# A change to a kernel

A Trainium2 kernel in raw Bass. Each change is traced through the code before it is run; then its result is given, and at the end why.

## The inputs

From the reference program:

~~~python
D_MODEL = 1024
BATCH = 1
SEQ = 512
DEPTH = 2
CHUNK = 64
N_META = 16
N_HEADS = 8
N_KV_HEADS = 2
HEAD_DIM = 128
KV_GROUP = N_HEADS // N_KV_HEADS
ATTN_WIDTH = N_HEADS * HEAD_DIM
IDX_HEADS = 8
IDX_DIM = 64
TOPK_MAX = 256
Q_BLOCK = 64
ROPE_THETA = 10000.0
RNN_WIDTH = D_MODEL
RNN_BLOCKS = 8
RNN_BLOCK_DIM = RNN_WIDTH // RNN_BLOCKS
RNN_CONV = 4
LRU_C = 8.0
CONV_WIDTH = D_MODEL
CONV_KERNEL = 31
D_FF = -(-8 * D_MODEL // (3 * 256)) * 256
N_BRANCH = 3
NORM_EPS = 1e-6
IN_SPLITS = (
    N_HEADS * HEAD_DIM,
    N_KV_HEADS * HEAD_DIM,
    N_KV_HEADS * HEAD_DIM,
    IDX_HEADS * IDX_DIM,
    IDX_DIM,
    IDX_HEADS,
    RNN_WIDTH,
    RNN_WIDTH,
    2 * CONV_WIDTH,
    N_BRANCH * D_MODEL,
)
IN_WIDTH = sum(IN_SPLITS)
DEPTH_2 = 1
GRID_W = 64
HEAD_DIM_2 = 64
ATTN_W = N_HEADS * HEAD_DIM_2
NA_WIN_H = 8
NA_WIN_W = 16
SSM_W = 512
SSM_GROUP = 16
SSM_GROUPS = SSM_W // SSM_GROUP
SSM_STATE = 64
N_DIR = 2
DT_MIN = 1e-3
DT_MAX = 1e-1
LAMBDA_RE_MAX = -1e-4
def setup_inputs(seed=0):
    out = dict(first_inputs(seed))
    for name, value in second_inputs(seed + 1).items():
        if name != "x":
            out[name + "_2"] = value
    return out
def setup_inputs(seed=0):
    import zlib
    import numpy as np
    out = dict(_drawn_inputs(seed))
    spreads = {}
    factors = {'mix_norm_g': 4.162,
     'q_norm_g': 8.0,
     'k_norm_g': 8.0,
     'rnn_ba': 8.0,
     'rnn_bx': 8.0,
     'conv_dw_b': 4.627,
     'conv_ln_g': 7.586,
     'conv_ln_b': 8.0,
     'ffn_norm_g': 4.947,
     'ffn1_norm_2': 4.015,
     'mix_norm_2': 6.203,
     'na_rpb_2': 64.0,
     'ssm_lam_re_2': 64.0,
     'ssm_lam_im_2': 38.976,
     'ssm_log_dt_2': 41.424,
     'ssm_b_re_2': 55.72,
     'ssm_b_im_2': 55.424,
     'ssm_c_re_2': 55.44,
     'ssm_c_im_2': 55.184,
     'ssm_glu_b_2': 200.0,
     'ffn2_norm_2': 15.692,
     'ple_norm_2': 200.0,
     'ple_w_gate_2': 29.28,
     'p_2': 7.408,
     'ple_w_proj_2': 7.397}
    for name, (base, spread) in spreads.items():
        noise = np.random.default_rng([zlib.crc32(name.encode()), seed]).standard_normal(out[name].shape)
        drawn = base * np.exp(spread * noise) if base else spread * noise
        out[name] = __import__('jax').numpy.asarray(drawn.astype(out[name].dtype))
    for name, factor in factors.items():
        out[name] = (out[name] * factor).astype(out[name].dtype)
    return out
~~~

## The kernel

This version passes the check below. Parts that the changes do not touch are left out, as marked.

~~~python
from contextlib import ExitStack
import numpy as np
import concourse.bass as bass
from concourse import mybir
F32 = mybir.dt.float32
F32R = mybir.dt.float32r
ALU = mybir.AluOpType
ACT = mybir.ActivationFunctionType
AX = mybir.AxisListType
P = 128
D = 1024
KD = D // P
DEPTH = 2
META = 16
SEQ = 512
# ... lines 16 to 19 left out
KV = 2
HD = 128
IXH = 8
# ... lines 23 to 25 left out
CONV = 4
DW = 31
NQT = SEQ // P
# ... lines 29 to 43 left out
NC = SEQ // SC
# ... lines 45 to 47 left out
QT = [NQT + 1, NQT]
# ... lines 49 to 65 left out
        self.b0, self.used, self.tiles, self.per, self.only = block, tuple(used), tiles, per, only
# ... lines 67 to 81 left out
PHASES += [("up2", 2 * KF, 1), ("down2", 8, 3), ("sin2", 4, 1), ("qkv2", 12, 1), ("glu2", 4, 1), ("mg_ssm2", 16, 1, 0),
           ("att2", 4, 0, 1), *ATT_MERGE, ("out2", 8, 1), ("up3", 2 * KF, 1), ("down3", 8, 3), *PLE]
def plan():
    at, block, used = {}, 0, [0, 0, 0]
# ... lines 86 to 98 left out
LAYER_COLS = [("mix_g", 8), ("q_g", 1), ("k_g", 1), ("cw", CONV * 8), ("cb", 8), ("ba", 8), ("bx", 8), ("lam", 8),
# ... lines 100 to 102 left out
    at, n = {}, 0
# ... lines 104 to 108 left out
        at[name] = n
        n += w
    return at, n
def build(nc, A_w, A_par, A_h, A_rope, A_gate, A_natab, A_namask, A_ssm, A_chunk, A_p, A_ident, A_out):
    AT, NBLK = plan()
    SRC = places(AT, NBLK)
    COL, NPAR = columns()
    ROW = T1 * 4
    with ExitStack() as ctx:
        sems = {}
        def sem(name):
            if name not in sems:
                sems[name] = ctx.enter_context(nc.semaphore(name))
            return sems[name]
# ... lines 123 to 147 left out
        def at(name, shape, off, dt=F32):
            n = 4
            for s in shape[1:]:
                n *= s
            assert ARENA + off + n <= END, (name, ARENA + off + n - END)
            return nc.alloc_sbuf_tensor_at(name, shape, dt, offset=ARENA + off), off + (n + 31) // 32 * 32
        o = 0
        q, o = at("q", [P, HEADS, T1], o)
        k, o = at("k", [P, KV, T1], o)
        v, o = at("v", [P, 5, KV * HD], o)
        mask, o = at("mask", [P, NQT, T1], o)
        wi, o = at("wi", [P, NQT, IXH], o)
        merged, end_merged = at("merged", [P, KD, T1], o)
        vT, o1 = at("vT", [P, KV, T1], o)
        rnn_w, o1 = at("rnn_w", [P, 2, 8, P], o1)
        assert o1 <= end_merged
        bhi, o = at("bhi", [P, KD, T1], end_merged, F32R)
        blo, o = at("blo", [P, KD, T1], o, F32R)
        area1 = o
        qi, o = at("qi", [P, 4, T1], o)
        ki, o = at("ki", [P, T1], o)
        rope, area2 = at("rope", [P, 4, T1], o)
        cu, _ = at("cu", [P, KD, T1], area1)
        ghi, _ = at("ghi", [P, KD, T1], area1, F32R)
        cgate, _ = at("cgate", [P, KD, T1], 0)
        glo, _ = at("glo", [P, KD, T1], 0, F32R)
        o = area2
        rx, o = at("rx", [P, T1 + CONV - 1], o)
        ru, o = at("ru", [P, T1], o)
        rr, o = at("rr", [P, T1], o)
        ri, o = at("ri", [P, T1], o)
        rt, o = at("rt", [P, T1], o)
        ra, o = at("ra", [P, T1], o)
        rb, o = at("rb", [P, T1], o)
        rh, o = at("rh", [P, T1], o)
        rg, o = at("rg", [P, T1], o)
        o = area2
        tsq, o = at("tsq", [P, 2, T1], o)
        tqg, o = at("tqg", [P, 2, T1], o)
        tsw, o = at("tsw", [P, 2, T1], o)
# ... lines 188 to 194 stand in the diff
        csq, _ = at("csq", [P, 2, T1], o)
        pts, o = at("pts", [P, 5, P], o)
        cx, o = at("cx", [P, 2, T1 + DW - 1], o)
        sg, o = at("sg", [P, T1], o)
        mt, o = at("mt", [P, T1], o)
        mx, o = at("mx", [P, 4], o)
        nmx, o = at("nmx", [P, 4], o)
        rsum, o = at("rsum", [P, 4], o)
        rrs, o = at("rrs", [P, 4], o)
        cstat, _ = at("cstat", [P, 3, T1], area2)
        o = area2
        fsq, o = at("fsq", [P, 2, T1], o)
        facc, o = at("facc", [P, T1], o)
        ftmp, o = at("ftmp", [P, 2, T1], o)
        fstd, o = at("fstd", [P, T1], o)
        frs, o = at("frs", [P, T1], o)
        o = 0
        ahi, o = at("ahi", [P, KF, T1], o, F32R)
        alo, o = at("alo", [P, KF, T1], o, F32R)
        fsl_place = o
        fsl, o = at("fsl", [P, T1], o)
        fpr, o = at("fpr", [P, T1], o)
        S = SEQ
        o = 0
        attn_hi, o = at("attn_hi", [P, 4, S], o, F32R)
        attn_lo, o = at("attn_lo", [P, 4, S], o, F32R)
        place_of_z = o
        zhi, o = at("zhi", [P, 4, S], o, F32R)
        zlo, o = at("zlo", [P, 4, S], o, F32R)
        place_of_u = o
        uin, o = at("uin", [P, 4, S], o)
        yv, o = at("yv", [P, 4, S], o)
        place_of_q = o
        q2, o = at("q2", [P, 4, S], o)
        k2, o = at("k2", [P, 4, S], o)
        v2, base2 = at("v2", [P, 4, S], o)
        w1s, o = at("w1s", [P, 8, 2, P], 0)
        ap_, o = at("ap_", [P, 2, 8, 4, 32], o)
        assert o <= place_of_z
        st_, o = at("st_", [P, 2, 8, NC + 1], place_of_z)
        w8, o = at("w8", [P, 8, NC], o)
        bb, o = at("bb", [P, 2, 8, 32], o)
        assert o <= place_of_u
        o = base2
        smp, o = at("smp", [P, 3, 32], o)
        sbc, o = at("sbc", [P, 4, 8, 32], o)
        spw, o = at("spw", [P, 20, 32], o)
        lc_r, o = at("lc_r", [P, 32, 5], o)
        lc_i, o = at("lc_i", [P, 32, 5], o)
        lb_r, o = at("lb_r", [P, 32, 4], o)
        lb_i, o = at("lb_i", [P, 32, 4], o)
        chk, o = at("chk", [P, NC], o)
        place_of_reps = o
        reps, o = at("reps", [P, 2, 8, 4, 32], o)
        zz, _ = at("zz", [P, 2, 8, NC], place_of_reps)
        cp_, o = at("cp_", [P, 2, 8, 5, 32], o)
        tm_, o = at("tm_", [P, 4, P], o)
        us, o = at("us", [P, 2, 4, NC], o)
        cs_, o = at("cs_", [P, 2, 8, NC], o)
        m4, o = at("m4", [P, 8, NC], o)
        merged2, o = at("merged2", [P, KD, S], base2)
        natab, o = at("natab", [P, HEADS, NAR, GW], o)
        namask, o = at("namask", [P, GW], o)
        sm2, o = at("sm2", [P, 3, S], place_of_u)
# ... lines 259 to 265 stand in the diff
        mlo, _ = at("mlo", [P, KD, S], place_of_u, F32R)
        o = 0
        psg, o = at("psg", [P, 2, S], o)
        pmt, o = at("pmt", [P, S], o)
        pin, o = at("pin", [P, 2, S], fsl_place)
        plo, o = at("plo", [P, 2, S], fsl_place, F32R)
        phi, o = at("phi", [P, 2, S], o, F32R)
        assert o <= area2
        o = 6 * ROW
        yout, o = at("yout", [P, KD, S], o)
        acc = [ctx.enter_context(nc.psum_tensor(f"acc{i}", [P, 2, 512], F32)) for i in range(2)]
        aux = [ctx.enter_context(nc.psum_tensor(f"aux{i}", [P, 2, 512], F32)) for i in range(2)]
        evac = [sem("acc0_evacuated"), sem("acc1_evacuated")]
        pe_block = sem("pe_block_done")
        def halves(ap2, T):
            return ap2.rearrange("p (a b) -> p a b", a=2)
        def accv(s, T):
            return halves(acc[s][:, 0, :], T) if T == 512 else acc[s][:, :, 0:T // 2]
        def col(name, layer=None, j=0, n=1):
            c = COL[(name, layer)] if layer is not None else COL[name]
            return par[:, c + j:c + j + n]
        def h_ready(eng, phase):
            n = phase.tiles
            for i in (n - 2, n - 1):
                eng.wait_ge(evac[phase.slot(i)], phase.nth(i) + 1)
        def hview(T):
            return h[:, :, T1 - T:T1]
        NORMS = ["mix0", "ffn0", "mix1", "ffn1", "ffn2_1", "mix2", "ffn2_2", "ple2", "final"]
        NORM_G = [("mix_g", 0), ("ffn_g", 0), ("mix_g", 1), ("ffn_g", 1), ("ffn1_g", None), ("mix2_g", None),
                  ("ffn2_g", None), ("ple_g", None), ("final_g", None)]
        NORM_AFTER = [None, "out0", "down0", "out1", "down1", "down2", "out2", "down3", "ple2"]
        NORM_T = [T1] * 3 + [SEQ] * 6
        block = ctx.enter_context(nc.Block())
        @block.sync
        def _(sp):
            for b in range(NBLK):
# ... lines 302 to 309 left out
        def _(pool):
            pool.wait_ge(sem("consts_set"), 3)
            def split(b, r, n):
# ... lines 313 to 319 left out
                pool.tensor_tensor(lo, w, hi.bitcast(F32), ALU.subtract).then_inc(sem("w_split"), 1)
# ... lines 321 to 325 left out
        def _(pe):
# ... lines 327 to 341 left out
            def tile(ph, i, rhs, T, nk=KD, m=0, step=0, each=None):
                s = ph.slot(i)
                n = ph.nth(i) + m * (step // 2)
                if ph.nth(i):
                    pe.wait_ge(evac[s], n)
                for c in range(ph.per):
                    b = ph.block(i) + c
                    pe.wait_ge(sem("w_split"), b + 1 + m * (step * ph.per))
                    k0, kk = cuts(nk, ph.per)[c]
                    if each is None:
                        products(s, b % 2, k0, kk, rhs, T, c == 0, c == ph.per - 1).then_inc(pe_block, 1)
                        continue
                    ready, base = each
                    for j in range(kk):
                        pe.wait_ge(sem(ready), base + k0 + j + 1)
                        p = products(s, b % 2, k0 + j, 1, rhs, T, c == 0 and j == 0, c == ph.per - 1 and j == kk - 1, w0=j)
                    p.then_inc(pe_block, 1)
# ... lines 359 to 369 left out
            def R(hi, lo, T, o=0):
                return lambda j: (hi[:, j, o:o + T], lo[:, j, o:o + T])
# ... lines 372 to 378 left out
            def ffn(i, up, down, T):
                sumsq(i)
                for j in range(2):
                    tile(AT[up], j, R(nhi, nlo, T), T, each=("norm_lo", i * KD) if j == 0 else None)
                with pe.Fori(1, KF) as m:
                    for j in range(2):
                        tile(AT[up], j, R(nhi, nlo, T), T, m=m, step=2)
                for j in range(2):
                    tile(AT[down], j, R(ahi, alo, T), T, nk=KF, each=("ff_lo", FFI[up] * KF + 1) if j == 0 else None)
                with pe.Fori(1, KD // 2) as m:
                    for j in range(2):
                        tile(AT[down], j, R(ahi, alo, T), T, nk=KF, m=m, step=2)
            def proj(l):
                qk, rhs = AT[f"qk{l}"], R(nhi, nlo, T1)
                T, mine = LT[l], R(nhi, nlo, LT[l], LO[l])
# ... lines 394 to 401 left out
                for e in range(10):
                    tile(qk, e, mine if e < 8 else rhs, T if e < 8 else T1,
                         each=("norm_lo", 2 * l * KD) if e == 0 else None)
# ... lines 405 to 422 left out
                for i in range(NQT):
# ... lines 424 to 426 left out
            def index(l):
                pe.wait_ge(sem("qi_done"), 5 * (l + 1))
                pe.wait_ge(sem("wi_copied"), l + 1)
                for i in range(NQT):
                    W = META + P * (i + 1)
                    for hh in range(IXH):
                        it = (l * NQT + i) * IXH + hh
                        if it >= 2:
                            pe.wait_ge(sem("ix_relu"), it - 1)
# ... lines 436 to 441 left out
            def rnn(l):
                ph, rhs = AT[f"rnn{l}"], R(nhi, nlo, T1)
                T, mine = LT[l], R(nhi, nlo, LT[l], LO[l])
                def gates(n):
                    it = l * 8 + n
                    pe.wait_ge(sem("rnn_conv"), 4 * (it + 1))
                    if n == 0:
                        pe.wait_ge(sem("rnn_w_loaded"), 16 * (l + 1))
                        pe.wait_ge(sem("ix_relu"), (l + 1) * NQT * IXH)
# ... lines 451 to 463 left out
            def ln_mean(l):
                for n in range(KD):
# ... lines 466 to 468 left out
                    W = LT[l] // 2
# ... lines 470 to 473 left out
            def ln_square(l):
                for n in range(KD):
                    pe.wait_ge(sem("cv_square"), l * 8 + n + 1)
                    W = LT[l] // 2
# ... lines 478 to 481 left out
            def mix(l):
# ... lines 483 to 486 left out
                def shape(i):
                    return (P, META + i * P, META + (i + 1) * P) if i < NQT else (META, 0, META)
# ... lines 489 to 500 left out
                def turn(j):
                    hh, i = items[j]
                    r, _, W = shape(i)
# ... lines 504 to 510 left out
                def values(j):
                    hh, i = items[j]
                    r, _, W = shape(i)
# ... lines 514 to 518 left out
                    for c, w in ps:
                        out = acc[s][:, 0, i * P:(i + 1) * P] if i < NQT else acc[s][:, 1, 0:META]
# ... lines 521 to 523 left out
                def merge_part(j):
# ... lines 525 to 530 left out
                    rhs = R(bhi, blo, T, o) if i else R(nhi, nlo, T, o)
# ... lines 532 to 555 left out
            def neighbours():
                items = [(hh, i) for hh in range(HEADS) for i in range(NQT)]
# ... lines 558 to 573 left out
                def merge_part(j):
                    i, a, z, end = NA_PARTS[j % NQT]
                    t = 2 * (j // NQT) + i
# ... lines 577 to 582 left out
                    rhs = R(zhi, zlo, S) if i else R(nhi, nlo, S)
# ... lines 584 to 604 left out
            def ssm():
                qkv = lambda i: tile(AT["qkv2"], i, R(nhi, nlo, S), S)
# ... lines 607 to 650 left out
            for l in range(DEPTH):
# ... lines 652 to 654 left out
                for n in range(16):
                    tile(AT[f"conv{l}"], n, R(nhi, nlo, T1), T1)
                rnn(l)
                mix(l)
                T, mine, branch = LT[l], R(nhi, nlo, LT[l], LO[l]), R(bhi, blo, LT[l], LO[l])
                ph = AT[f"mg_att{l}"]
                tile(ph, 0, mine, T)
                tile(ph, 1, branch, T, each=("br_lo", (l * 3 + 1) * KD))
                with pe.Fori(1, KD) as m:
                    tile(ph, 0, mine, T, m=m, step=2)
                    tile(ph, 1, branch, T, m=m, step=2)
                for n in range(KD):
                    if n == GATES_TO_MEAN:
                        ln_mean(l)
                    if n == GATES_TO_SQUARE:
                        ln_square(l)
                    tile(AT[f"conv_gate{l}"], n, mine, T)
                for n in range(KD):
                    tile(AT[f"conv_out{l}"], n, branch, T, each=("br_lo", (l * 3 + 2) * KD) if n == 0 else None)
                merges = R(ghi, glo, T, LO[l])
                for j in range(2):
                    tile(AT[f"out{l}"], j, merges, T, each=("mg_lo", l * KD) if j == 0 else None)
                with pe.Fori(1, KD // 2) as m:
                    for j in range(2):
                        tile(AT[f"out{l}"], j, merges, T, m=m, step=2)
                ffn(2 * l + 1, f"up{l}", f"down{l}", LT[l])
            ffn(4, "up2", "down2", SEQ)
            sumsq(5)
            for i in range(4):
                tile(AT["sin2"], i, R(nhi, nlo, S), S, each=("norm_lo", 5 * KD) if i == 0 else None)
            ssm()
            turn_v2()
            pe.wait_ge(sem("y_lo"), 4)
            for i in range(4):
                tile(AT["glu2"], i, R(zhi, zlo, S), S, nk=4)
            neighbours()
            for i in range(4):
                tile(AT[f"att_gate{2 * i}"], 0, R(nhi, nlo, S), S)
                b = AT[f"att_products{i}"].b0
                pe.wait_ge(sem("w_split"), b + 1)
                if i == 0:
                    pe.wait_ge(evac[1], AT["att2"].nth(3) + 1)
                    pe.wait_ge(sem("na_pt"), HEADS * NQT)
                if i >= 2:
                    pe.wait_ge(sem("att_product"), 2 * (i - 1))
                for e in range(2):
# ... lines 701 to 708 stand in the diff
            sumsq(7)
            pe.wait_ge(sem("p_lo"), 2)
            for half in range(2):
                b = AT[f"ple_products{half}"].b0
                pe.wait_ge(sem("w_split"), b + 1)
                if half:
                    pe.wait_ge(sem("ple_product"), 4)
                for e in (2, 3, 0, 1):
                    if (half, e) == (0, 0):
                        pe.wait_ge(sem("norm_std"), 8)
                    m = short(e, b % 2, 2 * e, 2, R(phi, plo, S))
                m.then_inc(pe_block, 1)
                for i in range(5) if half == 0 else range(5, KD):
                    tile(AT[f"ple_gate{i}"], 0, R(nhi, nlo, S), S, each=("norm_lo", 7 * KD) if i == 0 else None)
            sumsq(8)
        @block.scalar
        def _(act):
            def block_done(b):
                act.wait_ge(pe_block, b)
            def norm(i):
                T = NORM_T[i]
                if i == 0:
                    act.wait_ge(sem("h_loaded"), 16)
                    for j in range(KD):
                        if j >= 2:
                            act.wait_ge(sem("norm_added"), j - 1)
                        act.activation(fsq[:, j % 2, :], h[:, j, :], ACT.Square).then_inc(sem("norm_square"), 1)
                act.wait_ge(sem("norm_summed"), i + 1)
                act.activation(halves(fstd[:, 0:T], T), aux[0][:, :, 0:T // 2], ACT.Sqrt, bias=EPS, scale=1.0 / D)\
                   .then_inc(sem("norm_std"), 1)
                if i == 8:
                    return
                for j in range(KD):
                    act.wait_ge(sem("norm_scaled"), i * KD + j + 1)
                    act.activation(nhi[:, j, 0:T], ftmp[:, j % 2, 0:T], ACT.Copy).then_inc(sem("norm_hi"), 1)
            def ffn(i, up, T):
# ... lines 745 to 747 left out
                with act.Fori(0, KF) as m:
# ... lines 749 to 759 left out
            def squares(i, ph):
                with act.Fori(0, KD // 2) as m:
# ... lines 762 to 766 left out
            def proj(l):
# ... lines 768 to 797 left out
                for e in range(5):
# ... lines 799 to 808 left out
                    else:
                        act.activation(halves(x[0:64], T1), a[0:64], ACT.Copy)
                        act.activation(halves(x[64:128], T1), a[0:64], ACT.Copy)
                        act.activation(halves(wbuf[:, :], T1), a[64:96], ACT.Copy, scale=IXH ** -0.5 * IXD ** -0.5)\
# ... lines 813 to 828 left out
                act.activation(wi[:, :, :], aux[0][:, 1, 0:NQT * 32].rearrange("p (a b) -> p a b", a=NQT)[:, :, 0:IXH],
                               ACT.Copy).then_inc(sem("wi_copied"), 1)
            def index(l):
                for i in range(NQT):
                    W = META + P * (i + 1)
                    for hh in range(IXH):
                        it = (l * NQT + i) * IXH + hh
# ... lines 836 to 839 left out
                        act.activation(tsq[:, hh % 2, 0:W], src, ACT.Relu).then_inc(sem("ix_relu"), 1)
            def rnn(l):
# ... lines 842 to 866 left out
                act.wait_ge(sem("rnn_pad"), l + 1)
                for n in range(8):
# ... lines 869 to 873 left out
                    act.activation(halves(rx[:, CONV - 1:], T1), accv(sx, T1), ACT.Copy).then_inc(evac[sx], 1)
# ... lines 875 to 894 left out
            def mg_att(l):
                ph, T, o = AT[f"mg_att{l}"], LT[l], LO[l]
                with act.Fori(0, KD) as m:
# ... lines 898 to 947 left out
            def mix(l):
# ... lines 949 to 951 left out
                def heads_out(hh):
                    s = ph.slot(hh)
                    m = act.activation(q[:, hh, META:], acc[s][:, 0, :], ACT.Copy)
                    if QT[l] > NQT:
                        m = act.activation(q[:, hh, 0:META], acc[s][:, 1, 0:META], ACT.Copy)
                    m.then_inc(evac[s], 1)
                def exps(j):
                    b = j % 3
                    r, W = (P, META + (items[j][1] + 1) * P) if items[j][1] < NQT else (META, META)
# ... lines 961 to 963 left out
                def turned(j):
# ... lines 965 to 968 left out
                    if i < NQT:
# ... lines 970 to 975 left out
                def share(j):
                    b = j % 3
                    r, W = (P, META + (items[j][1] + 1) * P) if items[j][1] < NQT else (META, META)
# ... lines 979 to 1001 left out
            def neighbours():
                items = [(hh, i) for hh in range(HEADS) for i in range(NQT)]
# ... lines 1004 to 1117 left out
                        block_done(ph.block(3) + 1)
                    act.activation(zhi[:, i], yv[:, i], ACT.Copy).then_inc(sem("z_hi"), 1)
            def square_of(n):
                act.wait_ge(sem("ple_added"), n + 1)
                act.wait_ge(sem("norm_added"), n + 8 * KD)
                act.activation(fsq[:, 0], h[:, n], ACT.Square).then_inc(sem("norm_square"), 1)
            act.dma_start(h[:, :, :], A_h).then_inc(sem("h_loaded"), 16)
            act.dma_start(par[:, :], A_par).then_inc(sem("par_loaded"), 16)
            act.dma_start(ident[:, :], A_ident).then_inc(sem("ident_loaded"), 16)
            for l in range(DEPTH):
                norm(2 * l)
                act.wait_ge(sem("norm_lo"), (2 * l + 1) * KD)
                act.dma_start(rope[:, :, :], A_rope.rearrange("a p n -> p a n")).then_inc(sem("rope_loaded"), 16)
                act.dma_start(rnn_w[:, :, :, :].rearrange("p a b c -> p a (b c)"), A_gate[l].rearrange("a p n -> p a n"))\
                   .then_inc(sem("rnn_w_loaded"), 16)
                proj(l)
                index(l)
                if l == 0:
                    act.wait_ge(sem("lam_abs"), 1)
                    act.activation(prep[:, 1, :], prep[:, 0, :], ACT.Exp, scale=-1.0).then_inc(sem("lam_exp"), 1)
                conv_gates(l)
                act.wait_ge(sem("spc_done"), 1)
                rnn(l)
                mix(l)
                att_split(l)
                mg_att(l)
                squares(2 * l + 1, AT[f"out{l}"])
                ffn(2 * l + 1, f"up{l}", LT[l])
            ffn(4, "up2", SEQ)
            norm(5)
            act.wait_ge(sem("norm_lo"), 6 * KD)
            ssm_parameters()
            ph = AT["sin2"]
            for i in range(4):
                block_done(ph.block(i) + 1)
                act.activation(halves(uin[:, i], S), accv(ph.slot(i), S), ACT.Copy).then_inc(evac[ph.slot(i)], 1)
# ... lines 1154 to 1168 stand in the diff
            for n in range(KD):
                block_done(AT[f"ple_gate{n}"].b0 + 1)
                if n >= 2:
                    act.wait_ge(sem("ple_product"), n - 1)
                act.activation(halves(psg[:, n % 2], S), accv(n % 2, S), ACT.Sigmoid).then_inc(evac[n % 2], 1)
                if n:
                    square_of(n - 1)
            square_of(KD - 1)
            norm(8)
        @block.vector
        def _(dve):
            def block_done(b):
                dve.wait_ge(pe_block, b)
            chain = [0]
            def then(ins):
                chain[0] += 1
                ins.then_inc(sem("dve_step"), 1)
                dve.wait_ge(sem("dve_step"), chain[0])
            def norm(i):
                T = NORM_T[i]
                name, l = NORM_G[i]
                if i == 0:
                    then(dve.memset(facc[:, :], 0.0))
                    for j in range(KD):
                        dve.wait_ge(sem("norm_square"), j + 1)
                        if j:
                            dve.wait_ge(sem("norm_added"), j)
                        dve.tensor_tensor(facc[:, :], facc[:, :], fsq[:, j % 2], ALU.add).then_inc(sem("norm_added"), 1)
                    dve.wait_ge(sem("par_loaded"), 16)
                dve.wait_ge(sem("norm_std"), i + 1)
                then(dve.reciprocal(frs[:, 0:T], fstd[:, 0:T]))
                for j in range(KD):
                    if i < 8:
                        if j >= 2:
                            dve.wait_ge(sem("norm_lo"), i * KD + j - 1)
                        dve.scalar_tensor_tensor(ftmp[:, j % 2, 0:T], hview(T)[:, j], col(name, l, j), frs[:, 0:T],
                                                 ALU.mult, ALU.mult).then_inc(sem("norm_scaled"), 1)
                        dve.wait_ge(sem("norm_hi"), i * KD + j + 1)
                        dve.tensor_tensor(nlo[:, j, 0:T], ftmp[:, j % 2, 0:T], nhi[:, j, 0:T].bitcast(F32), ALU.subtract)\
# ... lines 1208 to 1211 left out
            def ffn(i, up, down, T, scale):
                norm(i)
                ph, f = AT[up], FFI[up]
                with dve.Fori(0, KF) as m:
# ... lines 1216 to 1221 left out
                    dve.tensor_tensor(alo[:, bass.ds(m, 1), 0:T], fpr[:, 0:T].unsqueeze(1),
                                      ahi[:, bass.ds(m, 1), 0:T].bitcast(F32), ALU.subtract).then_inc(sem("ff_lo"), 1)
                if up == "up3":
                    dve.wait_ge(sem("p_hi"), 1)
                    for n in range(2):
                        dve.tensor_tensor(plo[:, n], pin[:, n], phi[:, n].bitcast(F32), ALU.subtract).then_inc(sem("p_lo"), 1)
                add_to_h(AT[down], T, i + 1, scale)
            def add_to_h(ph, T, i, scale=1.0):
                dve.wait_ge(sem("norm_summed"), i)
                dve.memset(facc[:, :], 0.0).then_inc(sem("norm_clear"), 1)
                with dve.Fori(0, KD // 2) as m:
# ... lines 1233 to 1255 left out
                    then(dve.reciprocal(trs[:, 0:T], tstd[:, 0:T]))
                    dst = q[:, e, o:] if e < 8 else k[:, e - 8]
                    dve.tensor_tensor(dst, x, trs[:, 0:T], ALU.mult).then_inc(sem("qk_done"), 1)
                for e in range(5):
                    T, o = (LT[l], LO[l]) if e < 4 else (T1, 0)
                    x, w = tqg[:, e % 2, 0:T], tsw[:, e % 2, 0:T]
                    dve.wait_ge(sem("qi_swap"), l * 5 + e + 1)
                    then(dve.tensor_tensor(x, x, rope[:, 2, o:], ALU.mult))
                    then(dve.tensor_tensor(w, w, rope[:, 3, o:], ALU.mult))
                    dst = qi[:, e, o:] if e < 4 else ki[:, :]
                    dve.tensor_tensor(dst, x, w, ALU.add).then_inc(sem("qi_done"), 1)
            def index(l):
                dve.wait_ge(sem("wi_copied"), l + 1)
                for i in range(NQT):
                    W = META + P * (i + 1)
                    sc = mask[:, i, 0:W]
                    for hh in range(IXH):
                        it = (l * NQT + i) * IXH + hh
                        r, w = tsq[:, hh % 2, 0:W], wi[:, i, hh:hh + 1]
                        dve.wait_ge(sem("ix_relu"), it + 1)
                        if hh == 0:
                            dve.tensor_scalar(sc, r, w, None, ALU.mult).then_inc(sem("ix_acc"), 1)
                        else:
                            dve.wait_ge(sem("ix_acc"), it)
                            dve.scalar_tensor_tensor(sc, r, w, sc, ALU.mult, ALU.add).then_inc(sem("ix_acc"), 1)
                dve.wait_ge(sem("ix_acc"), (l + 1) * NQT * IXH)
            def choose(l, n):
                for i in range(NQT):
                    W = META + P * (i + 1)
                    sc = mask[:, i, 0:W]
                    if n == 0:
                        then(dve.memset(mask[0:CHUNK, i, W - CHUNK:W], BARRED))
                    for _ in range(TOPK // 8 // KD):
                        then(dve.max(top8[:, :], sc))
                        then(dve.match_replace(sc, top8[:, :], sc, CHOSEN))
                    if n == KD - 1:
# ... lines 1292 to 1300 stand in the diff
                    dve.wait_ge(evac[ph.slot(2 * n)], ph.nth(2 * n) + 1)
                    if n:
                        dve.wait_ge(sem("rnn_iu"), it)
                        dve.wait_ge(sem("rnn_gates"), it)
                    for j in range(CONV):
                        t = CONV - 1 - j
                        w = col("cw", l, t * 8 + n)
                        if j == 0:
                            dve.tensor_scalar(ru[:, :], rx[:, t:t + T1], w, col("cb", l, n), ALU.mult, ALU.add)\
                               .then_inc(sem("rnn_conv"), 1)
                        else:
                            dve.wait_ge(sem("rnn_conv"), 4 * it + j)
                            dve.scalar_tensor_tensor(ru[:, :], rx[:, t:t + T1], w, ru[:, :], ALU.mult, ALU.add)\
                               .then_inc(sem("rnn_conv"), 1)
                def rest(n):
                    it = l * 8 + n
                    dve.wait_ge(sem("rnn_i"), it + 1)
                    dve.scalar_tensor_tensor(ri[:, :], ri[:, :], 1.0, ru[:, :], ALU.add, ALU.mult).then_inc(sem("rnn_iu"), 1)
                    if n < 7:
                        taps(n + 1)
                    dve.wait_ge(sem("rnn_t"), it + 1)
                    dve.wait_ge(sem("rnn_a2"), it + 1)
                    dve.scalar_tensor_tensor(rb[:, :], rb[:, :], 1.0, rt[:, :], ALU.add, ALU.mult).then_inc(sem("rnn_m"), 1)
                    dve.wait_ge(sem("rnn_sqrt"), it + 1)
                    dve.wait_ge(sem("rnn_iu"), it + 1)
                    dve.tensor_tensor(rb[:, :], rb[:, :], ri[:, :], ALU.mult).then_inc(sem("rnn_b"), 1)
                    dve.wait_ge(sem("rnn_b"), it + 1)
                    dve.wait_ge(sem("rnn_a"), it + 1)
                    dve.tensor_tensor_scan(rh[:, :], ra[:, :], rb[:, :], 0.0, ALU.mult, ALU.add).then_inc(sem("rnn_scan"), 1)
                    dve.wait_ge(sem("rnn_scan"), it + 1)
                    dve.wait_ge(evac[ph.slot(2 * n + 1)], ph.nth(2 * n + 1) + 1)
                    T, o = LT[l], LO[l]
                    dve.tensor_tensor(rh[:, o:], rh[:, o:], rg[:, 0:T], ALU.mult).then_inc(sem("rnn_out"), 1)
                    dve.wait_ge(sem("br_hi"), (l * 3) * KD + n + 1)
                    dve.tensor_tensor(blo[:, n, o:], rh[:, o:], bhi[:, n, o:].bitcast(F32), ALU.subtract).then_inc(sem("br_lo"), 1)
                taps(0)
                for n in range(8):
# ... lines 1338 to 1343 stand in the diff
                    dve.tensor_tensor(halves(cu[:, n], T1), accv(1, T1), halves(csg[:, :], T1), ALU.mult)\
                       .then_inc(evac[1], 1)
                    choose(l, n)
                dve.sem_inc(sem("mask_done"), 1)
            def conv_taps(l):
                then(dve.memset(cx[:, :, 0:DW - 1], 0.0))
                for n in range(0, KD, 2):
                    done = (l * 8 + n) * DW
                    if n:
                        dve.wait_ge(sem("cv_conv"), done)
                    then(dve.tensor_copy(cx[:, :, DW - 1:], cu[:, n:n + 2]))
                    for j in range(DW):
                        t = DW - 1 - j
                        for z in range(2):
                            w = col("dw", l, t * 8 + n + z)
                            x, y = cx[:, z, t + LO[l]:t + T1], cu[:, n + z, LO[l]:]
                            if j == 0:
                                dve.tensor_scalar(y, x, w, col("db", l, n + z), ALU.mult, ALU.add).then_inc(sem("cv_conv"), 1)
                            else:
                                dve.wait_ge(sem("cv_conv"), done + 2 * j - 1 + z)
                                dve.scalar_tensor_tensor(y, x, w, y, ALU.mult, ALU.add).then_inc(sem("cv_conv"), 1)
                            yield
            def merged_tile(l, ph, i, m, gate, inst):
                T, o = LT[l], LO[l]
                s = ph.slot(i)
                block_done(ph.block(i) + 1)
                dve.wait_ge(sem("mg_add"), (2 * l + inst - 1) * KD + m + 1)
                dve.tensor_tensor(halves(mt[:, 0:T], T), accv(s, T), halves(gate, T), ALU.mult).then_inc(evac[s], 1)
                dve.wait_ge(evac[s], ph.nth(i) + 1)
                dve.tensor_tensor(merged[:, m, o:], merged[:, m, o:], mt[:, 0:T], ALU.add).then_inc(sem("mg_add"), 1)
            def mg_att(l, taps):
                ph, T, o = AT[f"mg_att{l}"], LT[l], LO[l]
                for n in range(KD):
                    dve.wait_ge(sem("br_hi"), (l * 3 + 1) * KD + n + 1)
                    dve.tensor_tensor(blo[:, n, o:], q[:, n, o:], bhi[:, n, o:].bitcast(F32), ALU.subtract).then_inc(sem("br_lo"), 1)
                for m in range(KD):
                    dve.wait_ge(evac[ph.slot(0)], ph.nth(2 * m) + 1)
                    merged_tile(l, ph, 2 * m + 1, m, sg[:, 0:T], 1)
                    for _ in range(TAPS_MERGE):
                        next(taps, None)
                for _ in taps:
                    pass
                dve.wait_ge(sem("cv_mean_read"), l + 1)
                for n in range(KD):
                    dve.tensor_tensor(cu[:, n, o:], cu[:, n, o:], cstat[:, 0, 0:T], ALU.subtract).then_inc(sem("cv_centred"), 1)
# ... lines 1389 to 1392 left out
                for n in range(KD):
                    dve.wait_ge(sem("br_hi"), (l * 3 + 2) * KD + n + 1)
                    dve.tensor_tensor(blo[:, n, o:], cu[:, n, o:], bhi[:, n, o:].bitcast(F32), ALU.subtract).then_inc(sem("br_lo"), 1)
                cg, co = AT[f"conv_gate{l}"], AT[f"conv_out{l}"]
                def low(n):
                    dve.wait_ge(sem("mg_hi"), l * KD + n + 1)
                    dve.tensor_tensor(glo[:, n, o:], merged[:, n, o:], ghi[:, n, o:].bitcast(F32), ALU.subtract)\
# ... lines 1400 to 1406 left out
            def mix(l, taps):
# ... lines 1408 to 1410 left out
                def score(j):
                    hh, i = items[j]
                    r, W = (P, META + (i + 1) * P) if i < NQT else (META, META)
# ... lines 1414 to 1418 left out
                    add = mask[0:r, i, 0:W] if i < NQT else zeros[0:r, 0:W]
# ... lines 1420 to 1423 left out
                def share(j):
                    hh, i = items[j]
                    r, W = (P, META + (i + 1) * P) if i < NQT else (META, META)
# ... lines 1427 to 1434 left out
                for j in range(len(items)):
                    share(j)
                    for _ in range(TAPS_ITEM[l][0]):
# ... lines 1438 to 1440 left out
                    for _ in range(TAPS_ITEM[l][1]):
# ... lines 1442 to 1448 left out
            def neighbours():
                items = [(hh, i) for hh in range(HEADS) for i in range(NQT)]
# ... lines 1451 to 1465 left out
                def part(t):
                    dve.wait_ge(sem("attn2_hi"), t + 1)
                    dve.tensor_tensor(attn_lo[:, t], acc[1][:, 0, :], attn_hi[:, t].bitcast(F32), ALU.subtract)\
# ... lines 1469 to 1473 left out
                for j in range(len(items)):
# ... lines 1475 to 1485 left out
                    if i == NQT - 1:
                        block_done(mg.block(2 * hh + 1) + 1)
                        then(dve.tensor_scalar(sg2[:, :], sg2[:, :], 0.5, 0.5, ALU.mult, ALU.add))
                        dve.tensor_tensor(halves(merged2[:, hh], S), accv(0, S), halves(sg2[:, :], S), ALU.mult)\
# ... lines 1490 to 1492 left out
            def reduce_angle(out, kk, x):
                then(dve.tensor_scalar(kk, x, float(1.0 / TWO_PI), MAGIC, ALU.mult, ALU.add))
                then(dve.tensor_scalar(kk, kk, MAGIC, None, ALU.subtract))
# ... lines 1496 to 1499 left out
            def ssm():
# ... lines 1501 to 1528 left out
                tt(w(14), w(14), w(15), ALU.subtract)
# ... lines 1530 to 1533 left out
                for p in range(5):
# ... lines 1535 to 1543 left out
                    if p < 4:
# ... lines 1545 to 1547 left out
                        tt(w(16), w(16), w(18), ALU.subtract)
# ... lines 1549 to 1552 left out
                for r in range(4):
# ... lines 1554 to 1562 left out
                    tt(bb[:, 0], bb[:, 0], t3, ALU.subtract)
# ... lines 1564 to 1607 left out
                    tt(zi, zi, t, ALU.subtract)
# ... lines 1609 to 1614 left out
                    for z, (a, b2, op) in enumerate(((zr, zi, ALU.subtract), (zi, zr, ALU.add))):
# ... lines 1616 to 1624 left out
                for r in range(4):
                    dve.wait_ge(sem("y_hi"), r + 1)
                    dve.tensor_tensor(zlo[:, r], yv[:, r], zhi[:, r].bitcast(F32), ALU.subtract).then_inc(sem("y_lo"), 1)
# ... lines 1628 to 1632 left out
                for i in range(4):
                    dve.wait_ge(sem("z_hi"), i + 1)
                    dve.tensor_tensor(zlo[:, i], yv[:, i], zhi[:, i].bitcast(F32), ALU.subtract).then_inc(sem("z_lo"), 1)
# ... lines 1636 to 1643 left out
                then(dve.reciprocal(pp(4), pp(4)))
                then(dve.tensor_tensor(pp(4), pp(4), pp(1), ALU.mult))
                then(dve.tensor_tensor(pp(5), pp(4), pp(4), ALU.mult))
                then(dve.tensor_scalar(pp(6), pp(5), 1.0 / 17, 1.0 / 15, ALU.mult, ALU.add))
                for d in (13, 11, 9, 7, 5, 3, 1):
                    then(dve.tensor_tensor(pp(6), pp(6), pp(5), ALU.mult))
                    then(dve.tensor_scalar(pp(6), pp(6), 1.0 / d, None, ALU.add))
                then(dve.tensor_tensor(pp(6), pp(6), pp(4), ALU.mult))
                then(dve.tensor_scalar(pp(3), pp(3), 0.0, None, ALU.max))
                then(dve.scalar_tensor_tensor(pp(6), pp(6), 2.0, pp(3), ALU.mult, ALU.add))
                for l in range(DEPTH):
                    for g, name in enumerate(("ba", "bx")):
                        then(dve.tensor_scalar(hba[:, l, g], col(name, l, 0, 8), 0.5, None, ALU.mult))
                then(dve.tensor_scalar(spc[:, :, :].rearrange("p a b -> p (a b)"), pp(6), 4.0, None, ALU.mult))
                dve.tensor_scalar(nspc[:, :, :].rearrange("p a b -> p (a b)"), pp(6), -4.0, None, ALU.mult)\
                   .then_inc(sem("spc_done"), 1)
            then(dve.memset(ones[:, :], 1.0))
            dve.sem_inc(sem("consts_set"), 1)
            then(dve.memset(zeros[:, :], 0.0))
            for name in ("mg_add", "ff_lo"):
                dve.sem_inc(sem(name), 1)
            dve.sem_inc(sem("consts_set"), 2)
            for l in range(DEPTH):
                norm(2 * l)
                proj(l)
                index(l)
                if l == 0:
                    decay_rates()
                conv_inputs(l)
                rnn(l)
                taps = conv_taps(l)
                mix(l, taps)
                mg_att(l, taps)
                add_to_h(AT[f"out{l}"], LT[l], 2 * l + 1)
                ffn(2 * l + 1, f"up{l}", f"down{l}", LT[l], 1.0)
            ffn(4, "up2", "down2", SEQ, 0.5)
# ... lines 1680 to 1698 stand in the diff
            dve.wait_ge(sem("norm_summed"), 8)
            dve.memset(facc[:, :], 0.0).then_inc(sem("norm_clear"), 1)
            dve.wait_ge(sem("norm_clear"), 8)
            for n in range(KD):
                dve.wait_ge(evac[n % 2], AT[f"ple_gate{n}"].nth(0) + 1)
                block_done(AT[f"ple_products{n // 4}"].b0 + 1)
                if n:
                    dve.wait_ge(sem("ple_added"), n)
                dve.tensor_tensor(pmt[:, :], aux[n % 4 // 2][:, n % 2, :], psg[:, n % 2], ALU.mult)\
                   .then_inc(sem("ple_product"), 1)
                dve.wait_ge(sem("ple_product"), n + 1)
                hv = h[:, n, T1 - S:T1]
                dve.tensor_tensor(hv, hv, pmt[:, :], ALU.add).then_inc(sem("ple_added"), 1)
                dve.wait_ge(sem("norm_square"), n + (8 * KD + 1))
                dve.wait_ge(sem("norm_added"), n + 8 * KD)
                dve.tensor_tensor(facc[:, :], facc[:, :], fsq[:, 0], ALU.add).then_inc(sem("norm_added"), 1)
            norm(8)
def cmul(dve, then, out_r, out_i, a, b, t, minus, last, twice=False):
    each = lambda o, x, y, op: then(dve.tensor_tensor(o, x, y, op))
    each(out_r, a[0], b[0], ALU.mult)
    each(t, a[1], b[1], ALU.mult)
    then(dve.tensor_tensor(out_r, out_r, t, ALU.subtract))
    each(out_i, a[0], b[1], ALU.mult)
    each(t, a[1], b[0], ALU.mult)
    then(dve.tensor_tensor(out_i, out_i, t, ALU.add))
    if minus:
        then(dve.tensor_scalar(out_i, out_i, -1.0, None, ALU.mult))
    dve.sem_inc(last, 4 if twice else 2)
def blocks_of(w):
    K, M = w.shape
    nk, per = K // P, -(-K // (P * BLK))
    t = w.reshape(nk, P, M // P, P).transpose(2, 1, 0, 3)
    out = np.zeros((M // P, P, per * BLK, P), w.dtype)
    for c, (k0, kk) in enumerate(cuts(nk, per)):
        out[:, :, c * BLK:c * BLK + kk] = t[:, :, k0:k0 + kk]
# ... lines 1734 to 1751 left out
def kernel(**inputs):
    import concourse.bacc as _bacc
    from concourse.bass_utils import run_bass_kernel_spmd as _run
    I = {n: np.asarray(a) for n, a in inputs.items()}
# ... lines 1756 to 1775 left out
    for l in range(DEPTH):
        cols += [tiles(I["mix_norm_g"][l], 8), tiles(I["q_norm_g"][l], 1), tiles(I["k_norm_g"][l], 1),
                 *[tiles(I["rnn_conv_w"][l, t], 8) for t in range(CONV)], tiles(I["rnn_conv_b"][l], 8),
# ... lines 1779 to 1822 left out
~~~

## The check

Each version is built for the chip and then run in the instruction-level simulator with its race detector on. The run must end, and the outputs must be finite and agree with the reference within bounds. A version can fail by a data race, a semaphore race, a deadlock, NaN or inf, wrong values, a read of memory that it has not written, or a refusal by the build. The simulator fills memory that was never written with NaN and refuses most reads of bytes that still belong to an earlier tile.

## Change 1, to the kernel above

~~~diff
--- before.py
+++ after.py
@@ -188,7 +188,7 @@
         tstd, o = at("tstd", [P, T1], o)
         trs, o = at("trs", [P, T1], o)
         wbuf, o = at("wbuf", [32, T1], o)
-        top8, o = at("top8", [P, 8], o)
+        top8, _ = at("top8", [P, 8], area2 + 9 * ROW)
         csg, _ = at("csg", [P, T1], area2 + 6 * ROW)
         o = area2
         sm, o = at("sm", [P, 3, T1], o)
@@ -259,7 +259,8 @@
         pts2, o = at("pts2", [P, 4, P], o)
         sg2, o = at("sg2", [P, S], o)
         mt2, o = at("mt2", [P, S], o)
-        sga, _ = at("sga", [P, 2, S], place_of_u)
+        sga, o1 = at("sga", [P, 2, S], base2 + 4 * KD * S)
+        mta, _ = at("mta", [P, S], o1)
         sc2, o = at("sc2", [P, 4, 3], o)
         assert o <= place_of_q
         mhi, _ = at("mhi", [P, KD, S], place_of_q, F32R)
@@ -701,8 +702,9 @@
                     m = short((2 * i + e) % 4, b % 2, 4 * e, 4, R(attn_hi, attn_lo, S))
                 m.then_inc(pe_block, 1)
                 tile(AT[f"att_gate{2 * i + 1}"], 0, R(nhi, nlo, S), S)
-            pe.wait_ge(sem("m2_lo"), KD)
-            with pe.Fori(0, KD // 2) as m:
+            for j in range(2):
+                tile(AT["out2"], j, R(mhi, mlo, S), S, each=("m2_lo", 0) if j == 0 else None)
+            with pe.Fori(1, KD // 2) as m:
                 for j in range(2):
                     tile(AT["out2"], j, R(mhi, mlo, S), S, m=m, step=2)
             ffn(6, "up3", "down3", SEQ)
@@ -1154,15 +1156,18 @@
             h_ready(act, ph)
             ssm()
             neighbours()
+            def merged_high(n):
+                act.wait_ge(sem("m2_add"), n + 1)
+                act.activation(mhi[:, n], merged2[:, n], ACT.Copy).then_inc(sem("m2_hi"), 1)
             for n in range(KD):
                 ph = AT[f"att_gate{n}"]
                 block_done(ph.b0 + 1)
                 if n >= 2:
                     act.wait_ge(sem("att_product"), n - 1)
                 act.activation(halves(sga[:, n % 2], S), accv(n % 2, S), ACT.Sigmoid).then_inc(evac[n % 2], 1)
-            for n in range(KD):
-                act.wait_ge(sem("m2_add"), n + 1)
-                act.activation(mhi[:, n], merged2[:, n], ACT.Copy).then_inc(sem("m2_hi"), 1)
+                if n:
+                    merged_high(n - 1)
+            merged_high(KD - 1)
             squares(6, AT["out2"])
             ffn(6, "up3", SEQ)
             norm(7)
@@ -1292,9 +1297,6 @@
                         then(dve.tensor_scalar(sc, sc, CHOSEN, NEG, ALU.not_equal, ALU.mult))
                         then(dve.memset(mask[0:CHUNK, i, W - CHUNK:W], NEG))
             def rnn(l):
-                dve.wait_ge(sem("ix_relu"), (l + 1) * NQT * IXH)
-                dve.memset(rx[:, 0:CONV - 1], 0.0).then_inc(sem("rnn_pad"), 1)
-                dve.wait_ge(sem("rnn_pad"), l + 1)
                 ph = AT[f"rnn{l}"]
                 def taps(n):
                     it = l * 8 + n
@@ -1338,6 +1340,9 @@
                     rest(n)
             def conv_inputs(l):
                 ph = AT[f"conv{l}"]
+                dve.wait_ge(sem("ix_relu"), (l + 1) * NQT * IXH)
+                dve.memset(rx[:, 0:CONV - 1], 0.0).then_inc(sem("rnn_pad"), 1)
+                dve.wait_ge(sem("rnn_pad"), l + 1)
                 for n in range(KD):
                     block_done(ph.block(2 * n + 1) + 1)
                     dve.wait_ge(evac[0], ph.nth(2 * n) + 1)
@@ -1680,19 +1685,20 @@
             norm(5)
             ssm()
             neighbours()
+            def merged_low(n):
+                dve.wait_ge(sem("m2_hi"), n + 1)
+                dve.tensor_tensor(mlo[:, n], merged2[:, n], mhi[:, n].bitcast(F32), ALU.subtract).then_inc(sem("m2_lo"), 1)
             for n in range(KD):
                 dve.wait_ge(evac[n % 2], AT[f"att_gate{n}"].nth(0) + 1)
                 block_done(AT[f"att_products{n // 2}"].b0 + 1)
-                dve.tensor_tensor(mt2[:, :], aux[n % 4 // 2][:, n % 2, :], sga[:, n % 2], ALU.mult)\
+                dve.tensor_tensor(mta[:, :], aux[n % 4 // 2][:, n % 2, :], sga[:, n % 2], ALU.mult)\
                    .then_inc(sem("att_product"), 1)
                 dve.wait_ge(sem("att_product"), n + 1)
-                dve.tensor_tensor(merged2[:, n], merged2[:, n], mt2[:, :], ALU.add).then_inc(sem("m2_add"), 1)
-                if n + 1 < KD:
-                    dve.wait_ge(sem("m2_add"), n + 1)
-            dve.wait_ge(sem("m2_add"), KD)
-            for n in range(KD):
-                dve.wait_ge(sem("m2_hi"), n + 1)
-                dve.tensor_tensor(mlo[:, n], merged2[:, n], mhi[:, n].bitcast(F32), ALU.subtract).then_inc(sem("m2_lo"), 1)
+                dve.tensor_tensor(merged2[:, n], merged2[:, n], mta[:, :], ALU.add).then_inc(sem("m2_add"), 1)
+                dve.wait_ge(sem("m2_add"), n + 1)
+                if n:
+                    merged_low(n - 1)
+            merged_low(KD - 1)
             add_to_h(AT["out2"], SEQ, 6)
             ffn(6, "up3", "down3", SEQ, 0.5)
             norm(7)
~~~

### Trace

**Step 1. Hunks in order.**
- `top8`: now placed at `area2 + 9 * ROW`, and `o` no longer advances. The next `at` chain restarts at `o = area2`.
- `sga`: moved from `place_of_u` to `base2 + 4 * KD * S`. A new buffer `mta` [P, S] follows it.
- PE: the single wait for `m2_lo` 8 is replaced by two unrolled `out2` tiles. The first uses `each=("m2_lo", 0)`, and the Fori now runs from 1.
- Scalar: `merged_high(n-1)` is interleaved with the gate sigmoids.
- Vector `rnn`: the `ix_relu` wait, the memset of `rx[:, 0:3]` and the `rnn_pad` increment and wait are removed.
- Vector `conv_inputs`: the same three lines are added at its head.
- Vector tail: `mta` replaces `mt2`, and `merged_low(n-1)` is interleaved.

**Step 2. Where does `top8` lie?**
T1 = 528, so ROW = 2112 bytes. From area2, `tsq`, `tqg` and `tsw` take two rows each, and `tstd`, `trs` and `wbuf` take one each. That is nine rows, 19008 bytes, so `top8` was already at area2+19008 and stays at 19008..19040. The offset does not change. Its neighbours in the rnn layout are:
- `rx` is 531*4 = 2124 bytes, rounded to 2144.
- Eight rows follow. `rg` is the last, at 2144 + 7*2112 = 16928, ending at 19040.

So `top8` shares all its 32 bytes with `rg` columns 520..527. Only ordering can keep the two apart.

**Step 3. `sga` and `mta` space.**
- `attn_hi` and `attn_lo` end at 16384, and `zhi` and `zlo` end at 32768 (`place_of_u`).
- `uin` and `yv` end at 49152 (`place_of_q`), and `q2`, `k2`, `v2` end at 73728 (`base2`).
- `merged2` spans 73728..90112, `sga` 90112..94208, `mta` 94208..96256.

The new pair lies on the start of `natab`. The vector engine reads that table for the scores. The first sigmoid waits for the block of `att_gate0`, which PE issues after the last neighbours product, and that product depends on the last score. The table is therefore dead by then.

`pin` at `fsl_place` = 2*22*2112 = 92928 also overlaps the pair. Its load is in left-out lines, but it must follow the use of `fsl` in up3, which comes after the merge. No clash is shown.

**Step 4. Can `mlo` and `mhi` now be written too early?**
`mlo` covers 32768..49152, where `sm2`, `pts2`, `sg2` and `mt2` lie. The first `mlo` write follows `m2_hi` 1, which follows sigmoid 1 and so the block of `att_gate1`. All neighbours work has finished. The gate product no longer uses `mt2` or the old `sga`, which would have been overwritten. `mhi` covers 49152..65536, the dead `q2` and `k2`. The remaining gates and products read `nhi`, `nlo` and `attn_hi`, `attn_lo` (0..16384), which is disjoint.

**Step 5. Merge loop by hand.**
- n=0: sigmoid 0; product to `mta`; `att_product` 1; add; `m2_add` 1; wait for 1.
- n=1: the scalar engine does sigmoid 1, incrementing `evac[1]`, then waits for `m2_add` 1 and writes `mhi[0]`. The vector engine takes evac, product and add, waits for `m2_add` 2, then for `m2_hi` 1, and writes `mlo[0]`.
- n=4: sigmoid 4 waits for `att_product` 3, so `sga` slot 0 (last read by product 2) is free.
- n=7: sigmoid, then `merged_high(6)` and `merged_high(7)`, with the vector engine ending at `m2_lo` 8.

Each sigmoid precedes the scalar wait that needs the previous add, so no cycle forms. `mta` is rewritten only after `m2_add` n+1 has been waited for.

**Step 6. PE `out2`.**
The j=0 tile waits for `m2_lo` 1..8 in turn, and each value proves `mhi[k]` as well, since the subtraction waited for `m2_hi`. The j=1 tile and Fori trips 1..3 come after `m2_lo` 8 on the same queue. Trip m uses evac count nth+m and split block b+1+2m, continuing from the unrolled m=0. First and last flags are set at k=0 and k=7. This closes.

**Step 7. Is the moved memset safe against `tsq`?**
`rx[:, 0:3]` is 12 bytes at area2, under `tsq`. Vector `index` ends with the wait for `ix_acc` (l+1)*32, so its reads are complete, and `ix_relu` covers the scalar writes. Between the memset and `taps(0)`, `conv_inputs` touches `cu`, `csg` at 12672..14784, `mask` and `top8`. The pad survives, and `rnn_pad` counts 1 then 2 as before.

**Step 8. What else did `rnn_pad` order?**
Before the change, the increment came after `conv_inputs(l)`, so after `choose(l, 7)` had finished with `top8`. The scalar `act.wait_ge(sem("rnn_pad"), l + 1)` therefore kept every later scalar write in rnn behind `choose`. Now `rnn_pad` reaches l+1 before the first `choose`. What still holds the scalar engine?

The last conv pair evacuates `acc[1]` through the `cu` product with `.then_inc(evac[1], 1)`, and `choose(l, 7)` comes after it. At that point both accumulators are free, and PE can run rnn tile 0 and then tile 1. The scalar engine copies `rx[:, CONV - 1:]` (area2+12..2124), which is harmless. For tile 1 it fills `rg`.

Meanwhile `choose(0, 7)` runs 4 tiles, each with 256/8/8 = 4 rounds of
`then(dve.max(top8[:, :], sc))`
`then(dve.match_replace(sc, top8[:, :], sc, CHOSEN))`.
That is 32 long instructions. `dve_step` is waited for only by the vector engine itself.

With l=0, the later `rg[:, 0:T]` has T = 528, as QT[0] = 5 includes the meta columns, so the written row includes columns 520..527, which are `top8`.

**Step 9. Could another wait close it?**
`rr`, `ri` and the other gate buffers need gate products, and `gates(0)` waits for `rnn_conv` 4, which only `taps(0)` gives after `choose`. `rg` needs only tile 2n+1, unless PE places that tile after `gates(n)` or the scalar engine fills `rg` after the gate work. Lines 451 to 463 and 875 to 894 are left out, and so are the waiters of `mask_done`. No printed wait after `rnn_pad` orders the n=0 `rg` write after `choose(0, 7)`. On the vector engine, `evac` for tile 1 is waited for only in `rest(0)`, at the read of `rg`.

**Step 10. Weighing.**
The merge rewrite, the PE unroll and the pad value all hold. The open fault is the scalar write of `rg` against the vector reads and writes of `top8` in layer 0: same 32 bytes, two engines, the ordering removed with the earlier `rnn_pad`. If met, the race detector should report it before wrong selections reach an output. The doubt is in the unseen order of the rnn tiles. The forecast is a data race.

Verdict before the run: it fails with a data race (chance of passing: 17 in 100).

### Result

The version failed with a data race.

~~~text
RaceCondition: Single-core race (core 0)
WRITE(rg_88) without proper synchronization with prior op READ(top8_95) which is DVE instruction #304, but this WRITE is only synchronized with DVE instructions through #282.
Prior Instruction I-21032 : DVE MatchReplace wait:S[dve_step]>=221 out=[dt.float32@mask_66_set+1584:[[2112, 128], [1, 528]]] in=[dt.float32@top8_95_set:[[8, 128], [1, 8]], dt.float32@mask_66_set+1584:[[2112, 128], [1, 528]]] imm_value=-3.4e+38  update:S[dve_step]++1
Current Instruction I-17741 : ACT Activation wait:S[pe_block_done]>=35 out=[dt.float32@rg_88_set:[[528, 128], [1, 528]]] in=[dt.float32@acc1_set:[[1024, 128], [512, 2], [1, 264]], 0, 1, 0] func=ActivationFunctionType.Gelu_apprx_tanh  update:S[acc1_evacuated]++1
~~~

## Trying a fix

Steps 8 to 10 found this fault: Activation I-17741 writes `rg_88` while MatchReplace I-21032, DVE #304, reads `top8_95`; ordering reaches only #282. Moving `top8` into `ru`, first written by `taps(0)`, removes the overlap, keeps the early pad and adds no arena space.

~~~diff
--- before.py
+++ after.py
@@ -189,5 +189,5 @@
         trs, o = at("trs", [P, T1], o)
         wbuf, o = at("wbuf", [32, T1], o)
-        top8, _ = at("top8", [P, 8], area2 + 9 * ROW)
+        top8, _ = at("top8", [P, 8], area2 + ROW + 32)
         csg, _ = at("csg", [P, T1], area2 + 6 * ROW)
         o = area2
~~~

Bytes 2144 to 2176 past `area2` lie under `tsq`, whose use is complete after the `ix_acc` and `ix_relu` waits, and in `ru`, first written by the vector engine after `choose`. They miss `rx`, `csg` and `rg`. No count or space total changes. The remaining risk is a hidden fault in left-out rnn lines or in the merge rewrite, notably the unseen `pin` load over `sga` and `mta`; a pass is likely. Chance of passing: 86 in 100.

The patched version passed the check.

The run confirms that moving `top8` cures the reported overlap while keeping the early `rnn_pad` and adding no wait; the patched version was not run on a chip. The new place relies on `tsq` being finished and `ru` untouched until `taps(0)`; the left-out ScalarE lines of rnn were judged only by the check. No overlap is given up, and no other printed place needs the same mend. The `sga` and `mta` places and the `out2` unroll passed only together, so no run proves any of them alone.

## Why change 1 failed

The rule comes from the code and the message: a write must be ordered after an earlier read of the same bytes. The overview page of the Trainium skill calls unsynchronised concurrent access to the same memory a real hazard. Before the change, `rnn(l)` gave `rnn_pad` after `conv_inputs(l)`, so the wait protected `top8`. A chip could replace wrong scores or get damaged `rg` columns (not run).

The trace in hindsight. The forecast of a data race was right, by the right cause. Step 8 decided it, with the shared bytes from step 2.

One count in step 8 is false: "256/8/8 = 4 rounds", "32 long instructions". It borrows `TOPK_MAX`; the kernel's `TOPK` is left out. If #282 is the last `cu` product, #304 is 22 instructions later. With two closing instructions per tile, that fits 2 rounds: 3·6 + 4 = 22, the last read of `top8`, and 16 max and match_replace instructions in all.

Step 9 left open whether hidden lines delay the `rg` write; the message settles that none does so enough. Step 3 on `pin` rested on left-out lines. The merge rewrite, the new `sga` and `mta` places and the unrolled `out2` also stand in the patched version, which passed the simulator.

To carry over. When a semaphore increment moves earlier, list everything its waiters were also held behind, not only the write it names. Then compare in bytes what those waiters read or write next with what the work that they are no longer held behind still reads or writes. A pair on two engines that shares bytes is a race if at least one side writes and no other wait or barrier orders the two.
